# A change to a kernel

A Trainium2 kernel in raw Bass. Each change is traced through the code before it is run; then its result is given, and at the end why.

## The inputs

From the reference program:

~~~python
D_MODEL = 2048
BATCH = 1
SEQ = 256
DEPTH = 1
Q_BLOCK = 128
HEAD_WIDTH = 128
MLA_HEADS = (D_MODEL // 2) // HEAD_WIDTH
MLA_NOPE_DIM = 128
MLA_ROPE_DIM = 64
MLA_V_DIM = 128
MLA_QK_DIM = MLA_NOPE_DIM + MLA_ROPE_DIM
MLA_Q_RANK = 768
MLA_KV_RANK = 512
MLA_WIDTH = MLA_HEADS * MLA_V_DIM
FOX_HEADS = (D_MODEL // 2) // HEAD_WIDTH
FOX_HEAD_DIM = HEAD_WIDTH
FOX_WIDTH = FOX_HEADS * FOX_HEAD_DIM
D_MIX = MLA_WIDTH + FOX_WIDTH
ROPE_THETA = 10000.0
NORM_EPS = 1e-6
IN_SPLITS = (MLA_Q_RANK, MLA_KV_RANK, MLA_ROPE_DIM, MLA_WIDTH,
             FOX_WIDTH, FOX_WIDTH, FOX_WIDTH, FOX_HEADS, FOX_WIDTH)
D_IN = (MLA_Q_RANK + MLA_KV_RANK + MLA_ROPE_DIM + MLA_WIDTH
        + 4 * FOX_WIDTH + FOX_HEADS)
HEAD_DIM = 128
HEADS_PER_GROUP = 4
DILATED_GROUPS = ((128, 1), (512, 4), (2048, 16))
N_ATT_GROUPS = 3
N_ATT_HEADS = N_ATT_GROUPS * HEADS_PER_GROUP
ATT_WIDTH = N_ATT_HEADS * HEAD_DIM
ATT_OUT_WIDTH = HEADS_PER_GROUP * HEAD_DIM
ROPE_DIM = HEAD_DIM // 4
def setup_inputs(seed=0):
    out = dict(first_inputs(seed))
    for name, value in second_inputs(seed + 1).items():
        if name != "x":
            out[name + "_2"] = value
    return out
def setup_inputs(seed=0):
    import zlib
    import numpy as np
    out = dict(_drawn_inputs(seed))
    spreads = {}
    factors = {'g_q_latent': 8.0,
     'g_kv_latent': 5.775,
     'g_post': 3.767,
     'ffn1_norm_2': 3.575,
     'mix_norm_2': 2.919,
     'sg_ln_g_2': 6.772,
     'sg_ln_b_2': 30.933,
     'sg_b_2': 4.781,
     'ffn2_norm_2': 4.054,
     'b_forget': 57.032}
    for name, (base, spread) in spreads.items():
        noise = np.random.default_rng([zlib.crc32(name.encode()), seed]).standard_normal(out[name].shape)
        drawn = base * np.exp(spread * noise) if base else spread * noise
        out[name] = __import__('jax').numpy.asarray(drawn.astype(out[name].dtype))
    for name, factor in factors.items():
        out[name] = (out[name] * factor).astype(out[name].dtype)
    return out
~~~

## The kernel

This version passes the check below. Parts that the changes do not touch are left out, as marked.

~~~python
import math
from contextlib import ExitStack
import concourse.bass as bass
from concourse import mybir
F32 = mybir.dt.float32
F32R = mybir.dt.float32r
I32 = mybir.dt.int32
ACT = mybir.ActivationFunctionType
ALU = mybir.AluOpType
AX = mybir.AxisListType
P = 128
D = 2048
SEQ = 256
HALVES = SEQ // P
W = 512
KD = D // P
CHUNKS = D // W
FF = 5632
KF = FF // P
FF_CHUNKS = FF // W
EPS_RMS = 1e-6
EPS_LN = 1e-5
QR, KVR, ROPE, NOPE = 768, 512, 64, 128
HEADS = 8
QK = NOPE + ROPE
FOX = HEADS * P
C_LAT, C_GM = 0, QR + KVR + ROPE
C_FQ = C_GM + HEADS * P
C_FK, C_FV, C_FL = C_FQ + FOX, C_FQ + 2 * FOX, C_FQ + 3 * FOX
C_GF = C_FL + HEADS
LAT = QR + KVR + ROPE + HEADS
LAT2 = LAT - 2 * W
MLA_SCALE = QK ** -0.5
FOX_SCALE = P ** -0.5
MASKED = -1e30
GROUPS_M = 3
PER_GROUP = 4
ATT_W = GROUPS_M * PER_GROUP * P
SG_GROUPS = 12
SG_W = SG_GROUPS * P
DILATIONS = (1, 4, 16)
MIX_ROPE = P // 4
MIX_SCALE = P ** -0.5
W2_QKV, W2_U, W2_VS, W2_GA, W2_GS = 0, 3 * ATT_W, 3 * ATT_W + SG_W, 3 * ATT_W + 2 * SG_W, 3 * ATT_W + 2 * SG_W + D
TILES = 2
RING = 4
AHEAD = 3
G_D = KD // TILES
GAINS = {"pre": 0, "lat": 16, "ffn1": 26, "mix": 42, "ffn2": 58, "sg_b": 74}
GAIN_ROWS = 86
NORMS = ("pre", "q", "kv", "post", "ffn1", "mix", "ln", "ffn2", "final")
FIRST_UNITS = ([("lat", G_D, W), ("lat", G_D, W), ("lat", G_D, LAT2)]
               + [("uq", QR // P // TILES, W)] * 3 + [("ukv", KVR // P // TILES, W)] * 4
               + [("fox", G_D, W)] * 6 + [("gate", G_D, W)] * 4)
FIRST_GROUPS = sum(g for _, g, _ in FIRST_UNITS)
LAT2_FIRST, LAT2_END = 2 * G_D, 3 * G_D
ALL_GROUPS = (FIRST_GROUPS + CHUNKS * G_D + 2 * (FF_CHUNKS * 2 * G_D + CHUNKS * KF // TILES)
# ... lines 58 to 60 left out
MLA_STEPS = [(5 * h + d, step, h) for h in range(HEADS)
             for d, step in ((0, "heads"), (1, "scores"), (3, "probs"), (4, "values"))]
FOX_STEPS = [(48 + 4 * h + d, step, h) for h in range(HEADS)
             for d, step in ((4, "values"), (0, "heads"), (1, "scores"), (3, "probs"))]
MIX_STEPS = [(8 * h + d, step, h, g) for h in range(PER_GROUP)
# ... lines 66 to 68 left out
def two_pi_parts():
    rest, parts = 2 * math.pi, []
    for _ in range(4):
        e = math.floor(math.log2(rest)) - 7
        parts.append(math.floor(rest / 2.0 ** e) * 2.0 ** e)
        rest -= parts[-1]
    return parts + [rest]
def raw_target(group):
    n = 16 * (group // RING + 1)
    if group >= LAT2_FIRST:
        n += 16 * ((min(group, LAT2_END - RING + group % RING) - LAT2_FIRST) // RING + 1)
    return n
class Place:
    def __init__(self):
        self.n = dict(group=0, unit=0, job=0, chunk=0, ready=0, score=0, value=0, copied=0)
        self.turn, self.adds = None, {}
    def target(self, what, more=0, times=1, ring=1):
        v = times * ((self.n[what] + more) // ring)
        if self.turn is not None and self.adds.get(what):
            v = v + self.turn * (times * self.adds[what] // ring)
        return v
    def loop(self, engine, turns, adds):
        with engine.Fori(0, turns) as i:
            before = dict(self.n)
            self.turn, self.adds = i, adds
            yield i
            for k in self.n:
                assert self.n[k] - before[k] == adds.get(k, 0), k
        for k, v in adds.items():
            self.n[k] += v * (turns - 1)
        self.turn, self.adds = None, {}
def build(nc, x, positions, w_in, w_uq, w_ukv, b_forget, w_out, g_post, ffn1_w_gate_2, ffn1_w_up_2,
# ... lines 101 to 103 left out
    with ctx:
        LINE = 2048
        top = (nc.sbuf_base + LINE - 1) // LINE * LINE
        def place_at(name, shape, dt, offset):
            size = int(np_prod(shape[1:])) * 4
            assert offset + size <= nc.sbuf_usable_end, (name, offset + size, nc.sbuf_usable_end)
            return nc.alloc_sbuf_tensor_at(name, shape, dt, offset=offset), (offset + size + 31) // 32 * 32
        xres, top = place_at("xres", [P, HALVES, D], F32, top)
        act_hi, top = place_at("act_hi", [P, KD, SEQ], F32R, top)
        act_lo, top = place_at("act_lo", [P, KD, SEQ], F32R, top)
# ... lines 114 to 116 left out
        fix, top = place_at("fix", [P, 544], F32, top)
# ... lines 118 to 134 left out
        o_sb, top = place_at("o_sb", [P, HALVES, D], F32, top)
        s1, pt1, qkT1 = lat[:, 0, 0:384], lat[:, 0, 384:768], lat[:, 0, 768:768 + 2 * SEQ]
        qrT, top = place_at("qrT", [P, SEQ], F32, top)
        pos_i, top = place_at("pos_i", [P, HALVES], I32, top)
# ... lines 139 to 143 left out
        ones, top = place_at("ones", [P, P], F32, top)
# ... lines 145 to 159 left out
        h_copy, _ = place_at("h_copy", [P, HALVES, W], F32R, top)
# ... lines 161 to 187 left out
        acc = [ctx.enter_context(nc.psum_tensor(f"acc{i}", [P, HALVES, W], F32)) for i in range(2)]
        tr = [ctx.enter_context(nc.psum_tensor(f"tr{i}", [P, W], F32)) for i in range(2)]
        s_ps = ctx.enter_context(nc.psum_tensor("s_ps", [P, W], F32))
        o_ps = ctx.enter_context(nc.psum_tensor("o_ps", [P, W], F32))
        def sem(name):
            return ctx.enter_context(nc.semaphore(name))
        raw_in = [sem(f"raw_in{i}") for i in range(RING)]
        hi_ready = sem("hi_ready")
        lo_ready = sem("lo_ready")
        group_used = sem("group_used")
        acc_free = [sem(f"acc_free{i}") for i in range(2)]
        chunk_ready = sem("chunk_ready")
        chunk_split = sem("chunk_split")
        ident_copied, h_copied = sem("ident_copied"), sem("h_copied")
        tr_done = sem("tr_done")
        tr_hi = sem("tr_hi")
        tr_free = [sem(f"tr_free{i}") for i in range(2)]
        x_in = [sem(f"x_in{c}") for c in range(CHUNKS)]
        ident_in, fix_in, rows_in, pos_in = sem("ident_in"), sem("fix_in"), sem("rows_in"), sem("pos_in")
        ones_ready, bias_in = sem("ones_ready"), sem("bias_in")
        ms_ready, root_ready, rs_ready = sem("ms_ready"), sem("root_ready"), sem("rs_ready")
        rope_ready = sem("rope_ready")
        scores_done, scores_used = sem("scores_done"), sem("scores_used")
        max_ready, probs_ready = sem("max_ready"), sem("probs_ready")
# ... lines 212 to 228 left out
        def _(sp):
            at = Place()
            def load(w, k, col, width=W, extra=None):
                slot = at.n["group"] % RING
                if at.n["group"] >= RING:
                    sp.wait_ge(lo_ready, at.target("group", 1 - RING))
                rows = w[k * TILES * P:(k + 1) * TILES * P, :].rearrange("(t p) n -> p t n", p=P)
                main = width - (HEADS if extra is not None else 0)
                cols = slice(col, col + main) if isinstance(col, int) else bass.ds(col, main)
                sp.dma_start(raw[:, slot, :, 0:main], rows[:, :, cols]).then_inc(raw_in[slot], 16)
                if extra is not None:
                    sp.dma_start(raw[:, slot, :, main:width],
                                 rows[:, :, extra:extra + HEADS]).then_inc(raw_in[slot], 16)
                at.n["group"] += 1
            def unit(w, groups, col, width=W, extra=None):
                for k in range(groups):
                    load(w, k, col, width, extra)
                at.n["unit"] += 1
            def ffn(w_gate, w_up, w_down):
                for i in at.loop(sp, FF_CHUNKS, dict(group=2 * G_D, unit=2)):
                    unit(w_gate, G_D, i * W)
                    unit(w_up, G_D, i * W)
                for c in range(CHUNKS):
                    unit(w_down, KF // TILES, c * W)
            for k in range(G_D):
                if k < CHUNKS:
                    sp.dma_start(xres[:, :, k * W:(k + 1) * W],
                                 x[:, k * W:(k + 1) * W].rearrange("(h p) n -> p h n", p=P)).then_inc(x_in[k], 16)
                load(w_in, k, 0)
            unit(w_in, G_D, W)
            unit(w_in, G_D, 2 * W, LAT2, extra=C_FL)
            for c in range(3):
                unit(w_uq, QR // P // TILES, c * W)
            for c in range(4):
# ... lines 263 to 278 left out
            for c in range(3):
                unit(w_in_2, G_D, W2_U + c * W)
            def merge_chunk(col):
                unit(w_in_2, G_D, col + W2_GA)
                unit(w_att_out_2, 2, col)
                unit(w_in_2, G_D, col + W2_GS)
                unit(w_sg_out_2, 6, col)
# ... lines 286 to 292 left out
            for c in range(CHUNKS):
                for half in range(HALVES):
                    sp.wait_ge(out_ready[half], c + 1)
                sp.dma_start(out[:, c * W:(c + 1) * W].rearrange("(h p) n -> p h n", p=P),
                             xres[:, :, c * W:(c + 1) * W]).then_inc(out_sent, 16)
            sp.wait_ge(out_sent, 16 * CHUNKS)
        @block.gpsimd
        def _(pool):
            nc.gpsimd.memset(ones[:], 1.0).then_inc(ones_ready, 1)
            nc.gpsimd.memset(ncT[:], 0.0).then_inc(ones_ready, 1)
            pool.dma_start(bfb[:], b_forget[:, :].partition_broadcast(P)).then_inc(bias_in, 16)
            pool.wait_ge(values_done, HEADS)
            pool.dma_start(gpost[:], g_post[:, :].partition_broadcast(P)).then_inc(gpost_in, 16)
            def copy_h_chunks(ready):
                pool.dma_start(ident_copy[:], ident.bitcast(F32R)).then_inc(ident_copied, 16)
                for i in range(FF_CHUNKS):
                    pool.wait_ge(chunk_ready, ready + i + 1)
                    pool.dma_start(h_copy[:], h_sb[:].bitcast(F32R)).then_inc(h_copied, 16)
            pool.wait_ge(fix_in, 16)
            pool.wait_ge(ident_in, 16)
            pool.wait_ge(group_used, after_first)
            copy_h_chunks(FFN1_READY)
            pool.wait_ge(group_used, after_ffn1)
            pool.dma_start(wsp_raw, sg_w_2.rearrange("g t s -> t g s")).then_inc(wsp_in, 16)
            pool.dma_start(mfix[:], mix_fixed).then_inc(mfix_in, 16)
            pool.dma_start(ln_g, sg_ln_g_2[:, :].partition_broadcast(P)).then_inc(ln_in, 16)
            pool.dma_start(ln_b, sg_ln_b_2[:, :].partition_broadcast(P)).then_inc(ln_in, 16)
            pool.wait_ge(ln_in, 32)
            n = 0
            for c in range(SG_W // W):
                cols = slice(c * W, (c + 1) * W)
                pool.wait_ge(ln_centred, c + 1)
                for half in range(HALVES):
                    nc.gpsimd.tensor_tensor(vs2[:, half, cols], vs2[:, half, cols], ln_g[:, cols],
                                            ALU.mult).then_inc(pool_step, 1)
                    n += 1
                    pool.wait_ge(pool_step, n)
                    nc.gpsimd.tensor_tensor(vs2[:, half, cols], vs2[:, half, cols], ln_b[:, cols],
                                            ALU.add).then_inc(ln_done, 1)
            pool.wait_ge(group_used, after_mixer)
            copy_h_chunks(FFN2_READY)
            pool.wait_ge(group_used, ALL_GROUPS - CHUNKS * KF // TILES + 8)
            pool.dma_start(gfinal[:], final_norm_2[:, :].partition_broadcast(P)).then_inc(gfinal_in, 16)
        @block.tensor
        def _(pe):
            at = Place()
            def groups(count, hi, lo, width=W, k0=0):
                if at.n["unit"] >= 2:
                    pe.wait_ge(acc_free[at.n["unit"] % 2], at.target("unit", 0, 2, 2))
                if at.n["chunk"]:
                    pe.wait_ge(chunk_split, at.target("chunk"))
                pair = acc[at.n["unit"] % 2]
                for j in range(count):
                    slot = at.n["group"] % RING
                    first, final = j == 0, j == count - 1
                    def product(left, right, t, half, start=False, stop=False):
                        k = j * TILES + t
                        return nc.tensor.matmul(
                            pair[:, half, 0:width], left[:, k, half * P:(half + 1) * P], right[:, slot, t, 0:width],
                            start=start, stop=stop, skip_group_check=True)
                    pe.wait_ge(hi_ready, at.target("group", 1))
                    for t in range(TILES):
                        for half in range(HALVES):
                            product(hi, whi, t, half, start=first and t == 0)
                    for t in range(TILES):
                        for half in range(HALVES):
                            product(lo, whi, t, half)
                    pe.wait_ge(lo_ready, at.target("group", 1))
                    for t in range(TILES):
                        for half in range(HALVES):
                            last = product(hi, wlo, t, half, stop=final and t == TILES - 1)
                    last.then_inc(group_used, 1)
                    at.n["group"] += 1
                    yield j
                at.n["unit"] += 1
            def job(blocks):
                bank = at.n["job"] % 2
                if at.n["job"] >= 2:
                    pe.wait_ge(tr_free[bank], at.target("job", 0, 1, 2))
                for rows, cols, src in blocks:
                    last = nc.tensor.transpose(tr[bank][0:rows, cols], src, ident[0:src.shape[0], 0:src.shape[0]])
                last.then_inc(tr_done, 1)
                at.n["job"] += 1
            def transpose_chunk(src, col=0, tiles=4, from_input=None):
                if from_input is not None:
                    pe.wait_ge(x_in[from_input], 16)
                else:
                    pe.wait_ge(chunk_ready, at.target("ready", 1))
                    at.n["ready"] += 1
                for b in range(tiles // 2):
                    job([(P, slice(t * SEQ + half * P, t * SEQ + half * P + P),
                          src[:, half, col + (2 * b + t) * P:col + (2 * b + t + 1) * P])
                         for t in range(2) for half in range(HALVES)])
                at.n["chunk"] += 1
            def transpose_h():
                pe.wait_ge(h_copied, at.target("copied", 1, 16))
                at.n["copied"] += 1
                at.n["ready"] += 1
                for b in range(2):
                    bank = at.n["job"] % 2
                    pe.wait_ge(tr_free[bank], at.target("job", 0, 1, 2))
                    for t in range(2):
                        for half in range(HALVES):
# ... lines 396 to 399 left out
                    at.n["job"] += 1
                at.n["chunk"] += 1
            def chunk_is_split():
                pe.wait_ge(chunk_split, at.target("chunk"))
            def opening(j, from_input=False):
                if j < CHUNKS:
                    transpose_chunk(xres, j * W, from_input=j if from_input else None)
            def opened(j):
                if j % 2 == 0:
                    later = min(j + 1, CHUNKS) - (j * TILES // 4 + 1)
                    pe.wait_ge(chunk_split, at.n["chunk"] - later)
            def scores(terms_of):
                if at.n["score"]:
                    pe.wait_ge(scores_used, at.n["score"])
                for cols, tok, keys in ((slice(0, 256), slice(P, 2 * P), slice(0, SEQ)),
                                        (slice(256, 384), slice(0, P), slice(0, P))):
                    terms = terms_of(tok, keys)
                    for n, (left, right) in enumerate(terms):
                        last = nc.tensor.matmul(s_ps[:, cols], left, right, start=(n == 0),
                                                stop=(n == len(terms) - 1), skip_group_check=True)
                last.then_inc(scores_done, 1)
                at.n["score"] += 1
            def transposed():
                for back in (1, 2):
                    n = at.n["job"] - back
                    pe.wait_ge(tr_free[n % 2], n // 2 + 1)
            def probs(src):
                job([(P, slice(b * P, (b + 1) * P), src[:, b * P:(b + 1) * P]) for b in range(3)])
            def values(sources):
                transposed()
                if at.n["value"]:
                    pe.wait_ge(values_used, at.n["value"])
                for qb, blocks in ((0, ((2, 0),)), (1, ((0, 0), (1, 1)))):
                    terms = [(pT[:, b * P:(b + 1) * P], v[:, kb, :]) for pT, v in sources for b, kb in blocks]
                    for n, (left, right) in enumerate(terms):
                        last = nc.tensor.matmul(o_ps[:, qb * P:(qb + 1) * P], left, right, start=(n == 0),
                                                stop=(n == len(terms) - 1), skip_group_check=True)
                last.then_inc(values_done, 1)
                at.n["value"] += 1
# ... lines 439 to 479 left out
                    if g == 0:
                        pe.wait_ge(probs_ready, 2 * HEADS + h + 1)
                    probs(s2[:, g, :])
                else:
                    values([(pt2[:, i, :], v2[:, :, (i * PER_GROUP + h) * P:(i * PER_GROUP + h + 1) * P])
                            for i in range(GROUPS_M)])
            pe.wait_ge(ident_in, 16)
            pe.wait_ge(rows_in, 16)
            job([(P, slice(0, GAIN_ROWS), gain_rows[:, :])])
            opening(0, from_input=True)
            opened(0)
            for j in groups(G_D, act_hi, act_lo):
                if j + 1 < G_D:
                    opening(j + 1, from_input=True)
                    opened(j + 1)
            for j in groups(G_D, act_hi, act_lo):
                if j == 3:
                    transpose_chunk(lat, 0)
# ... lines 498 to 512 left out
            def attention_at(n):
# ... lines 514 to 516 left out
                if n == 42:
                    pe.wait_ge(forget_v, 3)
                    pe.wait_ge(fix_in, 16)
                    pe.wait_ge(ones_ready, 2)
                    pe.wait_ge(scores_used, at.n["score"])
                    nc.tensor.matmul(s_ps[:, 0:8], tri, forget[:, 7, 0, :], start=True, stop=True,
# ... lines 523 to 525 left out
                    nc.tensor.matmul(s_ps[:, 8:16], ones[:], forget[:, 7, 0, :], start=False, stop=True,
                                     skip_group_check=True).then_inc(scores_done, 1)
                    at.n["score"] += 1
                if n == 44:
# ... lines 530 to 535 left out
            for c in range(6):
                for j in groups(G_D, act_hi, act_lo):
                    if n == 0:
                        for u in (8, 9):
                            pe.wait_ge(acc_free[u % 2], 2 * (u // 2 + 1))
                    attention_at(n)
                    n += 1
            for c in range(4):
                for j in groups(G_D, act_hi, act_lo):
                    if (c, j) == (0, 0):
                        for u in (14, 15):
                            pe.wait_ge(acc_free[u % 2], 2 * (u // 2 + 1))
                    attention_at(n)
                    n += 1
# ... lines 550 to 555 left out
                    if c == 0 and j == 3:
                        transpose_chunk(o_sb, 3 * W)
                    if c == 0 and j == 5:
                        chunk_is_split()
            def ffn(first_one):
                if first_one:
                    opening(0)
                    opened(0)
                for j in groups(G_D, act_hi, act_lo):
                    if first_one and j + 1 < G_D:
                        opening(j + 1)
                        opened(j + 1)
                    if not first_one and j == 3:
                        transpose_chunk(xres, 3 * W)
                    if not first_one and j == 5:
                        chunk_is_split()
                for j in groups(G_D, act_hi, act_lo):
                    pass
                pe.wait_ge(ident_copied, 16 if first_one else 32)
                for i in at.loop(pe, FF_CHUNKS - 1, dict(group=2 * G_D, unit=2, job=2, chunk=1, ready=1, copied=1)):
                    for j in groups(G_D, act_hi, act_lo):
                        if j == 3:
                            transpose_h()
                    for j in groups(G_D, act_hi, act_lo):
                        pass
                for c in range(CHUNKS):
                    for j in groups(KF // TILES, h_hi, h_lo):
                        if j == 3:
                            if c == 0:
                                transpose_h()
                            elif first_one:
                                transpose_chunk(xres, (c - 1) * W)
                        if c == 0 and j == KF // TILES - 3:
                            chunk_is_split()
# ... lines 590 to 659 left out
        def _(act):
# ... lines 661 to 675 left out
            def groups(count):
                for j in range(count):
                    split_hi(AHEAD)
                    at.n["group"] += 1
                    yield j
                at.n["unit"] += 1
            def unit_ready():
                act.wait_ge(group_used, at.target("group"))
            def pair():
                return acc[at.n["unit"] % 2], acc_free[at.n["unit"] % 2]
# ... lines 686 to 703 left out
            def opening(j, gain):
                if j < CHUNKS:
                    chunk_hi(act_hi, 4 * j, gain + 4 * j)
            def take_root(norm):
                n = NORMS.index(norm)
                act.wait_ge(ms_ready, n + 1)
                nc.scalar.activation(root[:, n, :], ms[:, n, :], ACT.Sqrt).then_inc(root_ready, 1)
            def load_root_table():
                nc.scalar.activation(spare[:], ms[:, 0, :], ACT.Sqrt)
            def scaled(norm, half):
                n = NORMS.index(norm)
                return rs[:, n, half:half + 1]
            def copy_out(dest, cols, norm, width=W):
                unit_ready()
                a, free = pair()
                nc.scalar.activation(dest[:, 0, cols], a[:, 0, 0:width], ACT.Copy,
                                     scale=scaled(norm, 0)).then_inc(free, 1)
            def activate(dest, func, norm):
                unit_ready()
                a, free = pair()
                for half in range(HALVES):
                    last = nc.scalar.activation(dest[:, half, :], a[:, half, :], func, scale=scaled(norm, half))
                    last.then_inc(free, 1)
            def norm_ready(norm):
                act.wait_ge(rs_ready, NORMS.index(norm) + 1)
            def job_out(dest, src_cols, rows=P):
                bank = at.n["job"] % 2
                act.wait_ge(tr_done, at.n["job"] + 1)
                nc.scalar.activation(dest, tr[bank][0:rows, src_cols], ACT.Copy).then_inc(tr_free[bank], 1)
                at.n["job"] += 1
            def softmax(src_of, scale):
                at.n["value"] += 1
                act.wait_ge(max_ready, at.n["value"])
                for qb in range(2):
                    last = nc.scalar.activation(src_of[qb], src_of[qb], ACT.Exp, bias=soft[:, 1, qb:qb + 1],
                                                scale=scale, accum_out=soft[:, 2, qb:qb + 1])
                last.then_inc(probs_ready, 1)
            act.dma_start(gain_rows[:], gains_by_row).then_inc(rows_in, 16)
            act.dma_start(fix[:, 0:P], fixed[:, 0:P]).then_inc(ident_in, 16)
            act.dma_start(fix[:, P:544], fixed[:, P:544]).then_inc(fix_in, 16)
            act.dma_start(pos_i[:], positions.rearrange("a (h p) -> p (a h)", p=P),
                          allow_slow_non_contiguous=True).then_inc(pos_in, 16)
            job_out(gains[:], slice(0, GAIN_ROWS))
            act.wait_ge(tr_free[0], 1)
            opening(0, GAINS["pre"])
            split_hi(0)
            split_hi(1)
            opening(1, GAINS["pre"])
            split_hi(2)
            opening(2, GAINS["pre"])
            for j in groups(G_D):
                if j == 0:
                    opening(3, GAINS["pre"])
                if j == 6:
                    take_root("pre")
            at.n["unit"] -= 1
            norm_ready("pre")
            copy_out(lat, slice(0, W), "pre")
            at.n["unit"] += 1
            for j in groups(G_D):
                if j == 3:
                    chunk_hi(lat_hi, 0, GAINS["lat"])
                if j == 4:
                    act.wait_ge(angle_ready, 1)
                    nc.scalar.activation(angle[:, 2:4], angle[:, 2:4], ACT.Sin).then_inc(trig_ready, 1)
                if j == 7:
# ... lines 770 to 844 left out
            def ffn(norm, first_one):
                gain = GAINS[norm]
                if first_one:
                    opening(0, gain)
                for j in groups(G_D):
                    if first_one and j + 1 < G_D:
                        opening(j + 1, gain)
                    if not first_one and j == 3:
                        chunk_hi(act_hi, 12, gain + 12)
                    if j == 6:
                        take_root(norm)
                    if j == 7:
                        norm_ready(norm)
                        activate(g_sb, ACT.Silu, norm)
                for j in groups(G_D):
                    pass
                for i in at.loop(act, FF_CHUNKS - 1, dict(group=2 * G_D, unit=2, job=2, chunk=1, ready=1)):
                    for j in groups(G_D):
                        if j == 3:
                            chunk_hi(h_hi, i * 4)
                        if j == 7:
                            activate(g_sb, ACT.Silu, norm)
                    for j in groups(G_D):
                        pass
                next_gain = GAINS["mix"]
                for c in range(CHUNKS):
                    for j in groups(KF // TILES):
                        if j == 3:
                            if c == 0:
                                chunk_hi(h_hi, KF - 4)
                            elif first_one:
                                chunk_hi(act_hi, 4 * (c - 1), next_gain + 4 * (c - 1))
                        if not first_one and c == CHUNKS - 1 and j == KF // TILES - 3:
                            load_root_table()
# ... lines 879 to 960 left out
        def _(dve):
            at = Place()
            steps, rotated = [0], [0]
            def settled(instruction):
                steps[0] += 1
                instruction.then_inc(vector_step, 1)
                dve.wait_ge(vector_step, steps[0])
            def split_lo(n):
                m = at.n["group"] + n
                if at.turn is None and m >= ALL_GROUPS:
                    return
                width = LAT2 if LAT2_FIRST <= m < LAT2_END else W
                slot = m % RING
                dve.wait_ge(hi_ready, at.target("group", n + 1))
                nc.vector.tensor_tensor(wlo[:, slot, :, 0:width], raw[:, slot, :, 0:width],
                                        whi[:, slot, :, 0:width].bitcast(F32), ALU.subtract).then_inc(lo_ready, 1)
            def groups(count):
                for j in range(count):
                    split_lo(AHEAD)
                    at.n["group"] += 1
                    yield j
                at.n["unit"] += 1
            def unit_ready():
                dve.wait_ge(group_used, at.target("group"))
            def pair():
                return acc[at.n["unit"] % 2], acc_free[at.n["unit"] % 2]
# ... lines 987 to 1010 left out
            def opening(j, gain):
                if j < CHUNKS:
                    chunk_lo(act_hi, act_lo, 4 * j, gain + 4 * j)
            def row_stats(dest, chunk, src, half):
                return nc.vector.bn_stats(dest[:, half, chunk, :], src)
            def mean_square(norm, source, count, eps, centred=False):
                n = NORMS.index(norm)
                for half in range(HALVES):
                    last = nc.vector.bn_aggr(moments[:, n, half, :], source[:, half, 0:count, :])
                settled(last)
                mean, var = moments[:, n, :, 0], moments[:, n, :, 1]
                if centred:
                    nc.vector.tensor_scalar(ms[:, n, :], var, eps, None, ALU.add).then_inc(ms_ready, 1)
                else:
                    settled(nc.vector.tensor_tensor(ms[:, n, :], mean, mean, ALU.mult))
                    nc.vector.scalar_tensor_tensor(ms[:, n, :], ms[:, n, :], eps, var,
                                                   ALU.add, ALU.add).then_inc(ms_ready, 1)
            def row_scale(norm):
                n = NORMS.index(norm)
                dve.wait_ge(root_ready, n + 1)
                nc.vector.reciprocal(rs[:, n, :], root[:, n, :]).then_inc(rs_ready, 1)
            def norm_ready(norm):
                dve.wait_ge(rs_ready, NORMS.index(norm) + 1)
            def scaled(norm, half):
                n = NORMS.index(norm)
                return rs[:, n, half:half + 1]
            def copy_out(dest, cols, norm, width=W):
                unit_ready()
                a, free = pair()
                nc.vector.tensor_scalar(dest[:, 1, cols], a[:, 1, 0:width], scaled(norm, 1), None,
                                        ALU.mult).then_inc(free, 1)
            def unit_out(u):
                dve.wait_ge(acc_free[u % 2], 2 * (u // 2 + 1))
            def job_out(dest, src_cols, rows=P, factor=None):
                bank = at.n["job"] % 2
                dve.wait_ge(tr_done, at.n["job"] + 1)
                if factor is None:
                    last = nc.vector.tensor_copy(dest, tr[bank][0:rows, src_cols])
                else:
                    last = nc.vector.tensor_scalar(dest, tr[bank][0:rows, src_cols], factor, None, ALU.mult)
                last.then_inc(tr_free[bank], 1)
                at.n["job"] += 1
            def rotate(x1, x2, cos, sin, tmp, out1=None, out2=None):
                if rotated[0]:
                    dve.wait_ge(rope_ready, rotated[0])
                rotated[0] += 1
                nc.vector.tensor_tensor(tmp[0], x1, cos, ALU.mult)
                nc.vector.tensor_tensor(tmp[1], x2, sin, ALU.mult)
                nc.vector.tensor_tensor(tmp[2], x2, cos, ALU.mult)
                settled(nc.vector.tensor_tensor(tmp[3], x1, sin, ALU.mult))
                nc.vector.tensor_tensor(x1 if out1 is None else out1, tmp[0], tmp[1], ALU.subtract)
                nc.vector.tensor_tensor(x2 if out2 is None else out2, tmp[2], tmp[3], ALU.add).then_inc(rope_ready, 1)
            def masked_scores(dest, mask, add=None):
                dve.wait_ge(scores_done, at.n["score"] + 1)
                for qb, cols, m in ((1, slice(0, 256), mask), (0, slice(256, 384), mask[:, P:2 * P])):
                    if add is None:
                        last = nc.vector.tensor_tensor(dest[:, cols], s_ps[:, cols], m, ALU.add)
                    else:
                        last = nc.vector.scalar_tensor_tensor(dest[:, cols], s_ps[:, cols], add[qb], m, ALU.add, ALU.add)
                last.then_inc(scores_used, 1)
                at.n["score"] += 1
            def row_max(blocks, axis, scale):
                dve.wait_ge(scores_used, at.n["score"])
                for qb, b in enumerate(blocks):
                    last = nc.vector.tensor_reduce(soft[:, 0, qb:qb + 1], b, axis, ALU.max)
                settled(last)
                nc.vector.tensor_scalar(soft[:, 1, :], soft[:, 0, :], -scale, None, ALU.mult).then_inc(max_ready, 1)
            def values_out(dest, col):
                at.n["value"] += 1
                dve.wait_ge(probs_ready, at.n["value"])
                settled(nc.vector.reciprocal(soft[:, 3, :], soft[:, 2, :]))
                dve.wait_ge(values_done, at.n["value"])
                for qb in range(HALVES):
                    last = nc.vector.tensor_scalar(dest[:, qb, col:col + P], o_ps[:, qb * P:(qb + 1) * P],
                                                   soft[:, 3, qb:qb + 1], None, ALU.mult)
                last.then_inc(values_used, 1)
            def add_residual(c, factor):
                unit_ready()
                a, free = pair()
                cols = slice(c * W, (c + 1) * W)
                nc.vector.scalar_tensor_tensor(xres[:, :, cols], a[:], factor, xres[:, :, cols],
                                               ALU.mult, ALU.add).then_inc(free, 2)
                dve.wait_ge(free, at.target("unit", 0, 2, 2) + 2)
                for half in range(HALVES):
                    last = row_stats(stats, c, xres[:, half, cols], half)
                last.then_inc(chunk_ready, 1)
            at.n["job"] += 1
            dve.wait_ge(tr_free[0], 1)
            opening(0, GAINS["pre"])
            split_lo(0)
# ... lines 1101 to 1104 left out
            def residual_stats(pair_of_chunks):
                for c in (2 * pair_of_chunks, 2 * pair_of_chunks + 1):
                    for half in range(HALVES):
                        last = row_stats(stats, c, xres[:, half, c * W:(c + 1) * W], half)
                settled(last)
            for j in groups(G_D):
                if j == 0:
                    opening(3, GAINS["pre"])
                if j in (4, 5):
                    for c in (2 * j - 8, 2 * j - 7):
                        dve.wait_ge(x_in[c], 16)
                    residual_stats(j - 4)
                if j == 6:
                    mean_square("pre", stats, 4, EPS_RMS)
                    row_scale("pre")
                if j == 7:
                    norm_ready("pre")
                    copy_out(lat, slice(0, W), "pre")
                    dve.wait_ge(acc_free[0], 2)
                    dve.sem_inc(chunk_ready, 1)
            sin, cos = angle[:, 2], angle[:, 3]
            for j in groups(G_D):
                if j == 0:
                    dve.wait_ge(pos_in, 16)
                    dve.wait_ge(fix_in, 16)
                    settled(nc.vector.tensor_copy(pos_f[:], pos_i[:]))
                    for half in range(HALVES):
# ... lines 1132 to 1263 left out
            def gate_chunk(c):
                u = 16 + c
                unit_out(u)
                dve.wait_ge(values_used, at.n["value"])
                cols = slice(c * W, (c + 1) * W)
                nc.vector.tensor_tensor(o_sb[:, :, cols], o_sb[:, :, cols], gate_tmp, ALU.mult).then_inc(chunk_ready, 1)
# ... lines 1270 to 1276 left out
            for c in range(4):
                for j in groups(G_D):
# ... lines 1279 to 1282 left out
                    if j == 7 and c < 3:
                        gate_chunk(c)
            def post_gain(c, a, free):
                cols = slice(c * W, (c + 1) * W)
                for half in range(HALVES):
                    nc.vector.tensor_tensor(o_sb[:, half, cols], a[:, half, :], gpost[:, cols],
                                            ALU.mult).then_inc(free, 1)
            for c in range(CHUNKS):
                for j in groups(G_D):
# ... lines 1292 to 1306 left out
                            mean_square("post", stats2, 4, EPS_RMS)
                        else:
                            post_gain(c, a, free)
            row_scale("post")
            unit_out(22)
            norm_ready("post")
            def post_chunk(c):
                cols = slice(c * W, (c + 1) * W)
                for half in range(HALVES):
                    last = nc.vector.scalar_tensor_tensor(xres[:, half, cols], o_sb[:, half, cols], scaled("post", half),
                                                          xres[:, half, cols], ALU.mult, ALU.add)
                last.then_inc(chunk_ready, 1)
            def final_gain(c):
                cols = slice(c * W, (c + 1) * W)
                for half in range(HALVES):
                    last = nc.vector.tensor_tensor(xres[:, half, cols], xres[:, half, cols], gfinal[:, cols], ALU.mult)
                last.then_inc(final_gained, 1)
            def ffn(norm, first_one):
                gain = GAINS[norm]
                if first_one:
                    post_chunk(0)
                    opening(0, gain)
                    post_chunk(1)
                    post_gain(CHUNKS - 1, acc[1], acc_free[1])
                    unit_out(23)
                for j in groups(G_D):
                    if first_one and j + 1 < CHUNKS:
                        opening(j + 1, gain)
                        if j + 2 < CHUNKS:
                            post_chunk(j + 2)
                    if first_one and j in (4, 5):
                        if j == 4:
                            dve.wait_ge(chunk_ready, at.n["ready"])
                        residual_stats(j - 4)
                    if not first_one and j == 3:
                        chunk_lo(act_hi, act_lo, 12, gain + 12)
                    if j == 6:
                        mean_square(norm, stats, 4, EPS_RMS)
                        row_scale(norm)
                def gated():
                    norm_ready(norm)
                    unit_ready()
                    dve.wait_ge(acc_free[(at.n["unit"] - 1) % 2], at.target("unit", -1, 2, 2) + 2)
                    a, free = pair()
                    for half in range(HALVES):
                        last = nc.vector.scalar_tensor_tensor(h_sb[:, half, :], a[:, half, :], scaled(norm, half),
                                                              g_sb[:, half, :], ALU.mult, ALU.mult)
                        last.then_inc(free, 1)
                    dve.wait_ge(free, at.target("unit", 0, 2, 2) + 2)
                    dve.sem_inc(chunk_ready, 1)
                for j in groups(G_D):
# ... lines 1358 to 1535 left out
def np_prod(shape):
    n = 1
    for s in shape:
        n *= s
    return n
_INS = ["x", "positions", "w_in", "w_uq", "w_ukv", "b_forget", "w_out", "g_post", "ffn1_w_gate_2", "ffn1_w_up_2",
        "ffn1_w_down_2", "w_in_2", "sg_ln_g_2", "sg_ln_b_2", "sg_w_2", "w_att_out_2", "w_sg_out_2", "w_out_2",
        "ffn2_w_gate_2", "ffn2_w_up_2", "ffn2_w_down_2", "final_norm_2"]
_DROP = {"x", "w_in", "w_uq", "w_ukv", "w_out", "ffn1_w_gate_2", "ffn1_w_up_2", "ffn1_w_down_2", "w_in_2", "sg_w_2",
         "w_att_out_2", "w_sg_out_2", "w_out_2", "ffn2_w_gate_2", "ffn2_w_up_2", "ffn2_w_down_2"}
_BY_ROW = ["g_pre", "g_q_latent", "g_kv_latent", "ffn1_norm_2", "mix_norm_2", "ffn2_norm_2", "sg_b_2"]
# ... lines 1547 to 1551 left out
    fixed = np.zeros((P, 544), f)
# ... lines 1553 to 1558 left out
        before = (s >= t) if d == 1 else ((t - s) % d == 0)
# ... lines 1560 to 1567 left out
def kernel(**inputs):
# ... lines 1569 to 1582 left out
    for name, a in arrays.items():
        args.append(nc.dram_tensor(name, a.shape, mybir.dt.from_np(a.dtype), kind="ExternalInput").ap())
    args.append(nc.dram_tensor("out", (SEQ, D), F32, kind="ExternalOutput").ap())
# ... lines 1586 to 1589 left out
~~~

## The check

Each version is built for the chip and then run in the instruction-level simulator with its race detector on. The run must end, and the outputs must be finite and agree with the reference within bounds. A version can fail by a data race, a semaphore race, a deadlock, NaN or inf, wrong values, a read of memory that it has not written, or a refusal by the build. The simulator fills memory that was never written with NaN and refuses most reads of bytes that still belong to an earlier tile. The race detector takes semaphore waits and drains, with what follows from them, as order. Queue order serves between TensorE's matmuls and transposes, except in the row-tile case below; on another engine it does not order a compute instruction's write after an earlier compute instruction's read, whatever the distance. It also counts as data races, when nothing orders them, two engines on one PSUM bank and 32-partition quadrant, reads included; two matmuls from different row tiles of one tiling mode into one bank and quadrant; and two Pool instructions in which different Q7 cores both read or both write the same 16 partitions, the cores being counted from each operand's start partition. A wait on an engine's compute instruction covers its earlier compute instructions. Most reads of SBUF or PSUM bytes last written under another tensor's name are refused, padding included.

## Change 1, to the kernel above

~~~diff
--- before.py
+++ after.py
@@ -197,11 +197,13 @@
         group_used = sem("group_used")
         acc_free = [sem(f"acc_free{i}") for i in range(2)]
         chunk_ready = sem("chunk_ready")
+        post_part = sem("post_part")
         chunk_split = sem("chunk_split")
         ident_copied, h_copied = sem("ident_copied"), sem("h_copied")
         tr_done = sem("tr_done")
         tr_hi = sem("tr_hi")
         tr_free = [sem(f"tr_free{i}") for i in range(2)]
+        x_first = sem("x_first")
         x_in = [sem(f"x_in{c}") for c in range(CHUNKS)]
         ident_in, fix_in, rows_in, pos_in = sem("ident_in"), sem("fix_in"), sem("rows_in"), sem("pos_in")
         ones_ready, bias_in = sem("ones_ready"), sem("bias_in")
@@ -250,8 +252,13 @@
                     unit(w_up, G_D, i * W)
                 for c in range(CHUNKS):
                     unit(w_down, KF // TILES, c * W)
+            sp.dma_start(fix[:, 0:P], fixed[:, 0:P]).then_inc(ident_in, 16)
             for k in range(G_D):
-                if k < CHUNKS:
+                if k == 0:
+                    for part, landed in enumerate((x_first, x_in[0])):
+                        cols = slice(part * (W // 2), (part + 1) * (W // 2))
+                        sp.dma_start(xres[:, :, cols], x[:, cols].rearrange("(h p) n -> p h n", p=P)).then_inc(landed, 16)
+                elif k < CHUNKS:
                     sp.dma_start(xres[:, :, k * W:(k + 1) * W],
                                  x[:, k * W:(k + 1) * W].rearrange("(h p) n -> p h n", p=P)).then_inc(x_in[k], 16)
                 load(w_in, k, 0)
@@ -300,6 +307,7 @@
         def _(pool):
             nc.gpsimd.memset(ones[:], 1.0).then_inc(ones_ready, 1)
             nc.gpsimd.memset(ncT[:], 0.0).then_inc(ones_ready, 1)
+            pool.wait_ge(group_used, G_D)
             pool.dma_start(bfb[:], b_forget[:, :].partition_broadcast(P)).then_inc(bias_in, 16)
             pool.wait_ge(values_done, HEADS)
             pool.dma_start(gpost[:], g_post[:, :].partition_broadcast(P)).then_inc(gpost_in, 16)
@@ -336,10 +344,10 @@
         @block.tensor
         def _(pe):
             at = Place()
-            def groups(count, hi, lo, width=W, k0=0):
+            def groups(count, hi, lo, width=W, opened_by_part=False):
                 if at.n["unit"] >= 2:
                     pe.wait_ge(acc_free[at.n["unit"] % 2], at.target("unit", 0, 2, 2))
-                if at.n["chunk"]:
+                if at.n["chunk"] and not opened_by_part:
                     pe.wait_ge(chunk_split, at.target("chunk"))
                 pair = acc[at.n["unit"] % 2]
                 for j in range(count):
@@ -373,13 +381,16 @@
                     last = nc.tensor.transpose(tr[bank][0:rows, cols], src, ident[0:src.shape[0], 0:src.shape[0]])
                 last.then_inc(tr_done, 1)
                 at.n["job"] += 1
-            def transpose_chunk(src, col=0, tiles=4, from_input=None):
-                if from_input is not None:
-                    pe.wait_ge(x_in[from_input], 16)
-                else:
-                    pe.wait_ge(chunk_ready, at.target("ready", 1))
+            def transpose_chunk(src, col=0, tiles=4, from_input=None, by_part=False):
+                if from_input is None:
+                    if not by_part:
+                        pe.wait_ge(chunk_ready, at.target("ready", 1))
                     at.n["ready"] += 1
                 for b in range(tiles // 2):
+                    if from_input is not None:
+                        pe.wait_ge(x_first if (from_input, b) == (0, 0) else x_in[from_input], 16)
+                    elif by_part:
+                        pe.wait_ge(post_part, b + 1)
                     job([(P, slice(t * SEQ + half * P, t * SEQ + half * P + P),
                           src[:, half, col + (2 * b + t) * P:col + (2 * b + t + 1) * P])
                          for t in range(2) for half in range(HALVES)])
@@ -403,9 +414,18 @@
                 pe.wait_ge(chunk_split, at.target("chunk"))
             def opening(j, from_input=False):
                 if j < CHUNKS:
-                    transpose_chunk(xres, j * W, from_input=j if from_input else None)
+                    transpose_chunk(xres, j * W, from_input=j if from_input else None,
+                                    by_part=j == 0 and not from_input)
+            def keep_warm(count):
+                for _ in range(count):
+                    nc.tensor.matmul(s_ps[:, 0:P], ones[:], ones[:], start=True, stop=True, skip_group_check=True)
+            def first_opened():
+                bank = at.n["job"] % 2
+                pe.wait_ge(tr_free[bank], at.n["job"] // 2)
             def opened(j):
-                if j % 2 == 0:
+                if j == 1:
+                    pe.wait_ge(chunk_split, at.n["chunk"] - 1)
+                elif j % 2 == 0:
                     later = min(j + 1, CHUNKS) - (j * TILES // 4 + 1)
                     pe.wait_ge(chunk_split, at.n["chunk"] - later)
             def scores(terms_of):
@@ -483,12 +503,15 @@
                 else:
                     values([(pt2[:, i, :], v2[:, :, (i * PER_GROUP + h) * P:(i * PER_GROUP + h + 1) * P])
                             for i in range(GROUPS_M)])
+            pe.wait_ge(ones_ready, 1)
+            keep_warm(9)
             pe.wait_ge(ident_in, 16)
             pe.wait_ge(rows_in, 16)
             job([(P, slice(0, GAIN_ROWS), gain_rows[:, :])])
             opening(0, from_input=True)
-            opened(0)
-            for j in groups(G_D, act_hi, act_lo):
+            keep_warm(7)
+            first_opened()
+            for j in groups(G_D, act_hi, act_lo, opened_by_part=True):
                 if j + 1 < G_D:
                     opening(j + 1, from_input=True)
                     opened(j + 1)
@@ -559,9 +582,11 @@
                         chunk_is_split()
             def ffn(first_one):
                 if first_one:
+                    keep_warm(16)
                     opening(0)
-                    opened(0)
-                for j in groups(G_D, act_hi, act_lo):
+                    keep_warm(6)
+                    first_opened()
+                for j in groups(G_D, act_hi, act_lo, opened_by_part=first_one):
                     if first_one and j + 1 < G_D:
                         opening(j + 1)
                         opened(j + 1)
@@ -739,10 +764,6 @@
                                                 scale=scale, accum_out=soft[:, 2, qb:qb + 1])
                 last.then_inc(probs_ready, 1)
             act.dma_start(gain_rows[:], gains_by_row).then_inc(rows_in, 16)
-            act.dma_start(fix[:, 0:P], fixed[:, 0:P]).then_inc(ident_in, 16)
-            act.dma_start(fix[:, P:544], fixed[:, P:544]).then_inc(fix_in, 16)
-            act.dma_start(pos_i[:], positions.rearrange("a (h p) -> p (a h)", p=P),
-                          allow_slow_non_contiguous=True).then_inc(pos_in, 16)
             job_out(gains[:], slice(0, GAIN_ROWS))
             act.wait_ge(tr_free[0], 1)
             opening(0, GAINS["pre"])
@@ -754,6 +775,11 @@
             for j in groups(G_D):
                 if j == 0:
                     opening(3, GAINS["pre"])
+                if j == 1:
+                    act.dma_start(fix[:, P:544], fixed[:, P:544]).then_inc(fix_in, 16)
+                if j == 2:
+                    act.dma_start(pos_i[:], positions.rearrange("a (h p) -> p (a h)", p=P),
+                                  allow_slow_non_contiguous=True).then_inc(pos_in, 16)
                 if j == 6:
                     take_root("pre")
             at.n["unit"] -= 1
@@ -1112,6 +1138,8 @@
                     opening(3, GAINS["pre"])
                 if j in (4, 5):
                     for c in (2 * j - 8, 2 * j - 7):
+                        if c == 0:
+                            dve.wait_ge(x_first, 16)
                         dve.wait_ge(x_in[c], 16)
                     residual_stats(j - 4)
                 if j == 6:
@@ -1310,6 +1338,16 @@
             row_scale("post")
             unit_out(22)
             norm_ready("post")
+            def post_first_chunk():
+                for part in range(2):
+                    cols = slice(part * (W // 2), (part + 1) * (W // 2))
+                    for half in range(HALVES):
+                        last = nc.vector.scalar_tensor_tensor(xres[:, half, cols], o_sb[:, half, cols],
+                                                              scaled("post", half), xres[:, half, cols],
+                                                              ALU.mult, ALU.add)
+                    last.then_inc(post_part, 1)
+                dve.wait_ge(post_part, 2)
+                dve.sem_inc(chunk_ready, 1)
             def post_chunk(c):
                 cols = slice(c * W, (c + 1) * W)
                 for half in range(HALVES):
@@ -1324,16 +1362,17 @@
             def ffn(norm, first_one):
                 gain = GAINS[norm]
                 if first_one:
-                    post_chunk(0)
+                    post_first_chunk()
                     opening(0, gain)
                     post_chunk(1)
-                    post_gain(CHUNKS - 1, acc[1], acc_free[1])
-                    unit_out(23)
                 for j in groups(G_D):
                     if first_one and j + 1 < CHUNKS:
                         opening(j + 1, gain)
                         if j + 2 < CHUNKS:
                             post_chunk(j + 2)
+                        if j == 0:
+                            post_gain(CHUNKS - 1, acc[1], acc_free[1])
+                            unit_out(23)
                     if first_one and j in (4, 5):
                         if j == 4:
                             dve.wait_ge(chunk_ready, at.n["ready"])
~~~

### Trace

1. Hunks in order.
- Semaphores: `post_part` and `x_first` are added.
- SP: `fix[:, 0:P]` (`ident_in`) moves onto SP's queue. The chunk 0 load of `xres` becomes two DMAs of 256 columns, on `x_first` and `x_in[0]`.
- Pool: the `bfb` DMA now follows `group_used >= 8`.
- PE `groups`: `k0` goes and `opened_by_part` skips the entry wait on `chunk_split`.
- PE `transpose_chunk`: the wait moves inside the loop over b, on `x_first`/`x_in` or `post_part`.
- PE: `keep_warm` writes `s_ps[:, 0:128]` from `ones`; `first_opened` waits on `tr_free`; `opened(1)` now waits.
- PE start and `ffn` use these.
- Act: the `fix[:, P:544]` and `pos_i` DMAs move to j == 1 and j == 2 of the first unit.
- DVE: a wait on `x_first`; `post_first_chunk`; `post_gain(3)` and `unit_out(23)` move into j == 0.

2. Split of x. Part 0 is columns 0:256 on `x_first`, part 1 is 256:512 on `x_in[0]`, 16 each. PE job b reads columns (2b+t)*128 for t = 0, 1: b = 0 reads 0:256 after `x_first`, b = 1 reads 256:512 after `x_in[0]`. For chunks 1 to 3 both jobs wait on `x_in[c]`. DVE statistics for c == 0 wait for both. Each DMA has its own semaphore, so the full 16 means landed, as the Trainium skill's DMA page requires.

3. Moved DMAs. Does anything consume `fix` or `pos_i` before Act issues them? DVE's printed waits, `pos_in` and `fix_in`, come in the second unit at j == 0; PE's `fix_in` at n == 42; Pool's `fix_in` after `gpost`. Act reaches j == 2 after `opening(3)`, which needs PE's groups 0 to 2. Those need `hi_ready`, `lo_ready`, `x_first`/`x_in`, `tr_free` and chunk splits, none behind `fix_in`. No cycle arises. `ident_in` still has a single producer, so `wait_ge(ident_in, 16)` is met only by that DMA.

4. `bfb`. Pool waits for `group_used` 8, the end of the first unit. The forget columns arrive with the LAT2 unit, groups 16 to 23, so a consumer of them needs `bias_in` only past group 8. The line with that wait is left out; nothing in groups 0 to 7 uses the forget bias. Pool's next wait, `values_done` 8, is later still.

5. `keep_warm` operands. `ones` is F32 [128, 128] in SBUF, already used as a left operand with an F32 right side at n == 42. Output is 128 columns in one bank. First call: PE waits `ones_ready >= 1`. Can the `ncT` memset satisfy that wait before `ones` is written? Both are Pool instructions, `ones` first. The GPSIMD queue is strict FIFO, and an instruction's completion needs all eight cores. Each core finishes its share of `ones` before starting `ncT`, so the first increment belongs to `ones`. The n == 42 wait for 2 still counts both.

6. `keep_warm` and `s_ps` readers. Calls 9 and 7 come before any score, so nobody reads the bank. The first `scores` overwrites with start=True, in PE order. The call of 16 in `ffn` follows the Fox heads: is DVE's last read of `s_ps` ordered before it? `gate_chunk` runs on DVE after `wait_ge(values_used, ...)`, later than all `masked_scores`. It increments `chunk_ready`, which PE waits on to transpose `o_sb`, for instance `transpose_chunk(o_sb, 3 * W)` in the output projection. A wait on a later DVE instruction covers its earlier ones. Any Act read in `softmax` precedes `probs_ready`, behind the final values that DVE consumes. The bank is quiet.

7. Bits. `keep_warm` sets start and stop; later groups in `s_ps` open with start=True, clearing that bank. At n == 42 the first matmul also opens with start=True. No partial sum is open in `s_ps` at any `keep_warm` call.

8. `first_opened` at the start. The gains job is 0 (bank 0); `opening(0)` makes jobs 1 (bank 1) and 2 (bank 0). With job = 3, bank = 1 and the wait is `tr_free[1] >= 1`, job 1, tiles 0 and 1. Group 0 uses k = 0, 1. In general job n-2 is number (n-2)//2 + 1 = n//2 in its bank, so the `ffn` call also waits for the right job.

9. Does `tr_free` cover the writes to `act_hi` and `act_lo`? `chunk_hi` and `chunk_lo` are left out. What prints agrees: PE expects one `tr_free` count per job, and `tr_hi` exists so that DVE can follow Act. DVE must read `tr` to make the low part, and `tr_free` says the bank is released. That the increment sits on the instruction writing `act_lo` cannot be read here; nothing printed contradicts it.

10. Later groups. After group 0, `opening(1)` makes chunk 2, and `opened(1)` waits `chunk_split >= 2 - 1 = 1`: chunk 0 whole, needed by group 1 (tiles 2, 3). Before group 2, chunk = 3 and later = 3 - 2 = 1: wait 2, covering tiles 4 and 5. Group 3 uses tiles 6, 7 of that chunk. Before group 4, chunk = 4, later = 4 - 3 = 1: wait 3. Before group 6, later = 0: wait 4. In `ffn` the same offsets apply from a larger base.

11. `post_first_chunk`. Part 0 writes columns 0:256 in both halves; the half 1 instruction increments `post_part` to 1, covering half 0. Part 1 raises it to 2. PE job b waits for b+1, matching its columns. `opening` with j == 0 and no input prints only in `ffn(first_one)`. The `sem_inc` on `chunk_ready` is a sequencer operation, but `wait_ge(post_part, 2)` precedes it, so it cannot run ahead of the writes. The total per chunk is still one, and PE adds one to `ready` without waiting. For `opening(1)` PE then needs two counts past its old base: that `sem_inc` and `post_chunk(1)`.

12. `post_gain` moved. Order on DVE is now: post 0, opening 0, post 1, opening 1, post 2, `post_gain(3)`, `unit_out(23)`, and at j == 1 opening 2, post 3. `post_chunk(3)` reads `o_sb` chunk 3 after `unit_out(23)` waits `acc_free[1] >= 24`, so the write is settled. PE meanwhile runs unit 24 in `acc[0]` (needs `acc_free[0] >= 24`, given by unit 22). Unit 25 in `acc[1]` waits `acc_free[1] >= 24`. So DVE reading `acc[1]` never meets a PE write there.

13. Deadlock test in `ffn`. PE's `opening(0)` needs `post_part`, which DVE raises first. DVE's `opening(0)` needs those transposes. PE group 0 needs splits issued three groups ahead. PE's `opening(1)` needs `post_chunk(1)`, issued before DVE's loop. PE's `opening(2)` needs `post_chunk(2)`, issued by DVE at j == 0 after PE's `opening(1)`. PE's `opening(3)` needs `post_chunk(3)`, issued at j == 1 after PE's `opening(2)`. Neither engine waits on its own later work. DVE's check at j == 4 finds all four chunk counts already issued.

14. Removed `k0`: the printed body never used it and no printed call passes it.

15. Weighing. No fault stands. The riskiest new access is PE's read of tiles 0 and 1 in group 0 after only `pe.wait_ge(tr_free[bank], at.n["job"] // 2)`. Its count is right, and its meaning rests on the unseen `chunk_lo` but fits the printed use. The next is `s_ps` in `ffn`, closed by the `chunk_ready` wait before the `o_sb` transposes. The forecast is a pass.

Verdict before the run: it passes the check (chance of passing: 87 in 100).

### Result

The version passed the check. It also gave the right result on a Trainium2 chip.

## Why change 1 passed

A near version failed with a semaphore race:

~~~text
SemaphoreRace: PE (I-1666) waits for semaphore $118 x_in0 >= 16, which can be met by SP (I-112) (incremented it to 16) and also by SP (I-113) (incremented it to 32): on hardware the wait may pass after either.
~~~

From that version to this one (the hunks that bear on the fault; 3 others are left out):

~~~diff
--- before.py
+++ after.py
@@ -204,4 +204,5 @@
         tr_hi = sem("tr_hi")
         tr_free = [sem(f"tr_free{i}") for i in range(2)]
+        x_first = sem("x_first")
         x_in = [sem(f"x_in{c}") for c in range(CHUNKS)]
         ident_in, fix_in, rows_in, pos_in = sem("ident_in"), sem("fix_in"), sem("rows_in"), sem("pos_in")
@@ -254,9 +255,11 @@
             sp.dma_start(fix[:, 0:P], fixed[:, 0:P]).then_inc(ident_in, 16)
             for k in range(G_D):
-                if k < CHUNKS:
-                    for part in range(2):
-                        cols = slice(k * W + part * (W // 2), k * W + (part + 1) * (W // 2))
-                        sp.dma_start(xres[:, :, cols],
-                                     x[:, cols].rearrange("(h p) n -> p h n", p=P)).then_inc(x_in[k], 16)
+                if k == 0:
+                    for part, landed in enumerate((x_first, x_in[0])):
+                        cols = slice(part * (W // 2), (part + 1) * (W // 2))
+                        sp.dma_start(xres[:, :, cols], x[:, cols].rearrange("(h p) n -> p h n", p=P)).then_inc(landed, 16)
+                elif k < CHUNKS:
+                    sp.dma_start(xres[:, :, k * W:(k + 1) * W],
+                                 x[:, k * W:(k + 1) * W].rearrange("(h p) n -> p h n", p=P)).then_inc(x_in[k], 16)
                 load(w_in, k, 0)
             unit(w_in, G_D, W)
@@ -386,5 +389,5 @@
                 for b in range(tiles // 2):
                     if from_input is not None:
-                        pe.wait_ge(x_in[from_input], 16 * (b + 1))
+                        pe.wait_ge(x_first if (from_input, b) == (0, 0) else x_in[from_input], 16)
                     elif by_part:
                         pe.wait_ge(post_part, b + 1)
@@ -1136,5 +1139,7 @@
                 if j in (4, 5):
                     for c in (2 * j - 8, 2 * j - 7):
-                        dve.wait_ge(x_in[c], 32)
+                        if c == 0:
+                            dve.wait_ge(x_first, 16)
+                        dve.wait_ge(x_in[c], 16)
                     residual_stats(j - 4)
                 if j == 6:
~~~

The place that could most easily break is the split load of `xres` chunk 0. Two SP DMAs of 256 columns each are in flight at once, and PE transposes the first half before needing the second. The line that keeps it right is `pe.wait_ge(x_first if (from_input, b) == (0, 0) else x_in[from_input], 16)`: each half raises its own semaphore once by 16.

The near version put both halves on `x_in[k]`, and PE waited `16 * (b + 1)`. Its message shows that `x_in0 >= 16` could be met by I-112 (to 16) or by I-113 (to 32). The checker's rule comes from that message. The DMA page of the Trainium skill supports it for the chip: with two DMAs on one semaphore, early engine increments of the later one can fill the count while the earlier has not landed. DVE's single wait for 32 needs both full increments; for chunk 0 it became `x_first` plus `x_in[0]`, at 16 each, and for the other chunks, loaded whole, `x_in[c]` at 16.

For the early group 0, `first_opened` waits `tr_free[1] >= 1`, which is job 1, tiles 0 and 1. That this count also covers the `act_hi` and `act_lo` writes rests on left-out `chunk_hi` and `chunk_lo`; the passing run agrees in the simulator.

The trace in hindsight. Step 2 decided it: one semaphore for each half, the point on which the near version failed. Step 6 was too broad in placing `gate_chunk` later than all `masked_scores`: the printed calls, for c < 3, fall inside the gate units, before the scores of the last Fox heads in `FOX_STEPS`. The `chunk_ready` chain that it names needs the call for chunk 3, which is left out and which feeds the `transpose_chunk(o_sb, 3 * W)` in that step. The recount gives `tr_free[1] >= 1` in step 8; `chunk_split` waits of 1, 2, 3 and 4 in step 10; and `acc_free` at 24 for units 22, 23, 24 and 25 in step 12.

Step 9 rested on the left-out `chunk_hi` and `chunk_lo`, and step 4 on the left-out `bias_in` consumer; the pass settles both doubts for the simulator. Step 6 leaned on partly left-out attention steps for `s_ps`, and the race detector found no conflict there. Step 5's order of the two memsets on `ones_ready` also stood.

To carry over. When one DMA is split so that a consumer can start on the first part, check that each part in flight has its own semaphore; an intermediate count on a shared one does not say which part landed.
